# A change to a kernel

A Trainium2 kernel in Tile for eight cores. Each change is traced through the code before it is run; then its result is given, and at the end why.

## The inputs

From the reference program:

~~~python
D_MODEL = 1024
BATCH = 1
SEQ = 512
DEPTH = 1
HEAD_DIM = 64
N_HEADS_NSA = 8
N_KV_NSA = 2
GROUP_NSA = N_HEADS_NSA // N_KV_NSA
N_HEADS_FOX = 8
MIX_WIDTH = (N_HEADS_NSA + N_HEADS_FOX) * HEAD_DIM
NSA_Q_W = N_HEADS_NSA * HEAD_DIM
NSA_KV_W = N_KV_NSA * HEAD_DIM
FOX_W = N_HEADS_FOX * HEAD_DIM
PROJ_SIZES = (NSA_Q_W, NSA_KV_W, NSA_KV_W, NSA_KV_W, NSA_KV_W, NSA_KV_W, NSA_KV_W,
              3 * N_HEADS_NSA, FOX_W, FOX_W, FOX_W, N_HEADS_FOX)
IN_WIDTH = sum(PROJ_SIZES)
D_FF = 2816
D_PLE = 256
ROPE_THETA = 500000.0
ROT_DIM = HEAD_DIM // 4
CMP_BLOCK = 32
CMP_STRIDE = 16
CMP_HIDDEN = 256
SEL_BLOCK = 64
SEL_TOPK = 16
WINDOW = 512
NSA_Q_BLOCK = 32
FOX_Q_BLOCK = 128
FORCED_SCORE = 1e6
EPS = 1e-6
NEG = -1e30
kernel_name = 'hybrid_nsa_fox_macaron_ple'
~~~

The reference program's inputs, by name, type and shape, before any split over the cores:

~~~text
x: bfloat16 [1, 512, 1024]
p: bfloat16 [1, 1, 512, 256]
ffn1_norm: bfloat16 [1, 1024]
ffn1_wg: bfloat16 [1, 1024, 2816]
ffn1_wu: bfloat16 [1, 1024, 2816]
ffn1_wd: bfloat16 [1, 2816, 1024]
mix_norm: bfloat16 [1, 1024]
w_in: bfloat16 [1, 1024, 2848]
b_forget: bfloat16 [1, 8]
q_norm_nsa: bfloat16 [1, 64]
k_norm_cmp: bfloat16 [1, 64]
k_norm_slc: bfloat16 [1, 64]
k_norm_win: bfloat16 [1, 64]
cmp_pos_k: bfloat16 [1, 32, 64]
cmp_pos_v: bfloat16 [1, 32, 64]
cmp_k_w1: bfloat16 [1, 2048, 256]
cmp_k_w2: bfloat16 [1, 256, 64]
cmp_v_w1: bfloat16 [1, 2048, 256]
cmp_v_w2: bfloat16 [1, 256, 64]
q_norm_fox: bfloat16 [1, 64]
k_norm_fox: bfloat16 [1, 64]
out_norm_nsa: bfloat16 [1, 512]
out_norm_fox: bfloat16 [1, 512]
w_out: bfloat16 [1, 1024, 1024]
ffn2_norm: bfloat16 [1, 1024]
ffn2_wg: bfloat16 [1, 1024, 2816]
ffn2_wu: bfloat16 [1, 1024, 2816]
ffn2_wd: bfloat16 [1, 2816, 1024]
ple_gate_norm: bfloat16 [1, 1024]
ple_w_gate: bfloat16 [1, 1024, 1024]
ple_w_proj: bfloat16 [1, 256, 1024]
ple_norm: bfloat16 [1, 1024]
~~~

## The kernel

This version passes the check below. Parts that the changes do not touch are left out, as marked.

~~~python
import numpy as np
import ml_dtypes
import concourse.bass as bass
from concourse import mybir
BF = mybir.dt.bfloat16
F16 = mybir.dt.float16
F32 = mybir.dt.float32
I32 = mybir.dt.int32
AF = mybir.ActivationFunctionType
ALU = mybir.AluOpType
AX = mybir.AxisListType
GROUPS = [list(range(8))]
EPS = 1e-6
SCHEDULE = """
G2:PE:
G0:PE:
zs2:DVE:
t12:DVE:
sq2:ACT:
t22:POOL:
rc:PE:4
zs0:DVE:
# ... lines 23 to 38 left out
re2:ACT:
ss1:PE:0
G3:PE:
re0:ACT:
kku:DVE:
rl1:ACT:
qk2:DVE:
hk:PE:4
re1:ACT:
kvu:DVE:
vp1:PE:1
kvl:DVE:
hv:PE:
vv1:ACT:
# ... lines 53 to 203 left out
def input_shard_spec():
    c = ("core_a", "core_b", "hbm")
    return {
        "ffn1_wg": (None, None, c), "ffn1_wu": (None, None, c), "ffn1_wd": (None, c, None),
        "ffn2_wg": (None, None, c), "ffn2_wu": (None, None, c), "ffn2_wd": (None, c, None),
        "p": (None, None, c, None),
    }
# ... lines 211 to 236 left out
def kernel(tc, ins, outs):
    nc = tc.nc
    EN = mybir.EngineType
    V, A, P, T, S = nc.vector, nc.scalar, nc.gpsimd, nc.tensor, nc.sync
# ... lines 241 to 246 left out
    with tc.sbuf_pool(name="wp", bufs=1) as wp, tc.sbuf_pool(name="sp", bufs=1) as sp, \
# ... lines 248 to 250 left out
        def psum(shape, dt=F32, bank=None):
            if bank is None:
                bank = rot[0]
                rot[0] = (rot[0] + 1) % 8
            return pp.tile(shape, dt, name="ps", tag=f"ps{bank}")
        def mm(o, l, r, start, stop):
            return T.matmul(o, l, r, start=start, stop=stop)
        x_sb = sp.tile([128, 4, 1024], BF, name="x_sb", tag="xsb")
        xv = ins["x"][0].rearrange("(t p) c -> p t c", p=128)
        def load_x(ts):
            for t in ts:
                S.dma_start(out=x_sb[:, t, :], in_=xv[:, t, :])
        ident = wp.tile([128, 128], BF, name="idbs")
        gf1 = wp.tile([128, 8], BF, name="gc_f1")
        load_x((0,))
        S.dma_start(out=ident[:], in_=idb_d[:, :])
        S.dma_start(out=gf1[:], in_=ins["ffn1_norm"][0, :].rearrange("(t p) -> p t", p=128))
        load_x((1,))
        ident = ident[:]
        cb = wp.tile([128, cb_np.shape[1]], BF, name="cb")
        negid, ones, cmask, triu, blk, qident = [cb[:, i * 128:(i + 1) * 128] for i in range(6)]
        mcq = cb[:, 768:892]
        def load_ffn(nm, chunks, dma, between=None):
            wg = wp.tile([128, 8, 352], BF, name=nm + "g")
            wu = wp.tile([128, 8, 352], BF, name=nm + "u", tag="fu")
            wd = wp.tile([128, 3, 1024], BF, name=nm + "d", tag="fd")
# ... lines 277 to 288 left out
        f1 = load_ffn("ffn1", 4, S.dma_start, between=lambda: load_x((2, 3)))
        S.dma_start(out=cb[:], in_=cb_d[:, :])
        x64 = wp.tile([64, 1024], BF, name="x64")
        S.dma_start(out=x64[:], in_=ins["x"][0][bass.ds(pid * 64, 64), :])
        def gain_cols(nm, dma=S.dma_start):
            g = wp.tile([128, 8], BF, name="gc_" + nm)
            dma(out=g[:], in_=ins[nm][0, :].rearrange("(t p) -> p t", p=128))
            return g
        gmix = gain_cols("mix_norm")
        w = ins["w_in"][0]
        win = wp.tile([128, 8, 708], BF, name="win")
        def wpiece(col, src, n):
            S.dma_start(out=win[:, :, col:col + n], in_=src.rearrange("(t p) c -> p t c", p=128))
        def kvsrc(i):
            return w[:, 512 + i * 128:512 + (i + 1) * 128][:, bass.ds((pid // 4) * 64, 64)]
# ... lines 304 to 316 left out
        c16 = wp.tile([128, c16_np.shape[1]], F16, name="c16")
        S.dma_start(out=c16[:], in_=c16_d[:, :])
        id16, perm, shift, shiftp = c16[:, 0:128], c16[:, 128:256], c16[:, 256:320], c16[:, 320:384]
        cos2, sin2 = c16[:, 384:896], c16[:, 896:1408]
        w1t = wp.tile([128, 2, 16, 256], BF, name="w1t", tag="w1")
        w1 = {"k": w1t[:, 0], "v": w1t[:, 1]}
        w1v_ = {s: ins[f"cmp_{s}_w1"][0].rearrange("(j p) c -> p j c", p=128) for s in "kv"}
        S.dma_start(out=w1["k"][:, 0:8], in_=w1v_["k"][:, 0:8])
        posn = wp.tile([16, 2, 128], BF, name="posn")
        for si, s in enumerate("kv"):
            S.dma_start(out=posn[:, si, :], in_=ins[f"cmp_pos_{s}"][0].rearrange("(j a) d -> j (a d)", a=2))
        gh = wp.tile([128, 3], BF, name="gh")
# ... lines 329 to 332 left out
        gkc = wp.tile([32, 64], BF, name="gkc")
        S.dma_start(out=gkc[0:31, :], in_=ins["k_norm_cmp"][0, :].partition_broadcast(31))
        bfg = wp.tile([128, 1], BF, name="bfg")
        S.dma_start(out=bfg[:], in_=ins["b_forget"][0, bass.ds(pid, 1)].partition_broadcast(128))
        NOSYNC = mybir.DependencyInfo(mybir.DependencyClass.NoSync, mybir.DependencyReason.DATA)
        tables = {"cur": None, "users": []}
        def preload(name):
            i = A.preload_act_table_set(name)
            for u in tables["users"]:
                tc.add_manual_dep(i.ins, u.ins.name, NOSYNC, reason="act table order")
            tables["cur"], tables["users"] = i, []
        def act(o, i_, func, **kw):
            i = A.activation(o, i_, func, **kw)
            if tables["cur"] is not None:
                tc.add_manual_dep(i.ins, tables["cur"].ins.name, NOSYNC, reason="act table order")
            tables["users"].append(i)
            return i
        def bc(ap, axis, shape):
            return ap.unsqueeze(axis).broadcast_to(shape)
        one32 = wp.tile([1, 1], F32, name="one32")
        P.memset(one32[:], 1.0)
        eps_t = wp.tile([128, 1], F32, name="eps_t")
        P.memset(eps_t[:], EPS)
        xfl = wp.tile([128, 1], F32, name="xfl")
        P.memset(xfl[:], 1e-4)
        def rsqrt(v, scale, shape):
            tg = f"rq{shape[0]}_{shape[1]}"
            y = tp.tile(shape, F32, name="rqy", tag=tg)
            act(y[:], v, AF.Ln, bias=eps_t[0:shape[0], :], scale=scale)
            act(y[:], y[:], AF.Exp, scale=-0.5)
            return y
        def scaled_and_ss(hps, gain, mat, odt=F32, between=None):
            ss = psum([128, 64])
            hg = tp.tile([128, 8, 64], odt, name="hg", tag="hg" if odt == F32 else "hgb")
            sq = tp.tile([128, 512], BF, name="sq")
            for c, (h, d0, n) in enumerate(hps):
                A.activation(sq[:, d0 * 64:(d0 + n) * 64], h, AF.Square)
                V.tensor_tensor(hg[:, d0:d0 + n, :], h.rearrange("p (d t) -> p d t", d=n), bc(gain[:, d0:d0 + n], 2, [128, n, 64]), op=ALU.mult)
                for d in range(d0, d0 + n):
                    mm(ss[:], mat, sq[:, d * 64:(d + 1) * 64], d == 0, d == 7)
                if between:
                    between(c, hg)
            return hg, ss
        def normed(hps, gain, odt, nm, mat=None, scale=1.0 / 1024, parts=(8,)):
            hg, ss = scaled_and_ss(hps, gain, ones if mat is None else mat)
            R = rsqrt(ss[:], scale, [128, 64])
            res = []
            d = 0
            for i, n in enumerate(parts):
                a = sp.tile([128, n, 64], odt, name=f"{nm}_{i}")
                V.tensor_tensor(a[:], hg[:, d:d + n, :], bc(R[:], 1, [128, n, 64]), op=ALU.mult)
                res.append(a)
                d += n
            return res
        AGP = (2, 2, 4)
        def gather(a, nm, row=None):
            nch = len(a)
            recv = [sp.tile([128, 8, a[c].shape[1] * 64], a[0].dtype, name=f"{nm}r{c}", tag=f"ag{c}") for c in range(nch)]
            rr = [] if row is None else [sp.tile([128, 8, 64], F32, name="row" + nm, tag="R1")]
            al = recv + rr
            with tc.collective(replica_groups=GROUPS, shared_outs=[r[:] for r in al], sems=len(al)) as cc:
                incs = [cc.remote_dma_broadcast_einops(al[c][:], a[c][:].rearrange("p d t -> p (d t)") if c < nch else row,
                                                       remote_sem=cc.sems[c], repeat="R p f -> S p R f") for c in range(len(al))]
                for c in range(len(al)):
                    cc.wait_inc(cc.sems[c], incs[c], acquire=[al[c][:]])
            aT = [recv[c][:, :, i * 64:(i + 1) * 64] for c in range(nch) for i in range(a[c].shape[1])]
            return (aT, rr[0][:].rearrange("p r t -> p (r t)")) if rr else aT
        def gather_row(row):
            r = sp.tile([128, 8, 64], F32, name="row", tag="R1")
            with tc.collective(replica_groups=GROUPS, shared_outs=[r[:]], sems=1) as cc:
                inc = cc.remote_dma_broadcast_einops(r[:], row, remote_sem=cc.sems[0], repeat="R p f -> S p R f")
                cc.wait_inc(cc.sems[0], inc, acquire=[r[:]])
            return r[:].rearrange("p r t -> p (r t)")
        FT = [128, 128, 96]
        def ffn(rhs, wts, resid, nm, colR, hooks, banks, then=None):
            wg, wu, wd = wts
            hid = sp.tile([128, 3, 512], BF, name=nm + "hid", tag="hid")
# ... lines 410 to 423 left out
            def glu(*halves):
                st = []
                for ft, h in halves:
# ... lines 427 to 429 left out
                    gr, th, ur, sl = [tp.tile([128, 256], F32, name=n)[0:m, :] for n in ("gr", "thh", "ur", "slh")]
# ... lines 431 to 437 left out
                    R = R[0:m, cs]
                    def one(gr=gr, g=g, R=R, th=th):
                        V.tensor_tensor(gr, g, R, op=ALU.mult)
                        act(th, gr, AF.Tanh, scale=0.5)
# ... lines 442 to 501 left out
            sr3 = sp.tile([128, 4, 8, 64], BF, name=nm + "sr3", tag="wo")
            send = [sp.tile([128, 8, 2, 64], BF, name=f"{nm}s{c}", tag=f"snd{c}")[:] for c in range(3)]
            send += [sr3[:, k].unsqueeze(2) for k in range(2)]
            recv = [sp.tile([128, 8, 128], BF, name=f"{nm}v{c}", tag=f"rcv{c}")[:] for c in range(3)] + [sr3[:, 2], sr3[:, 3]]
            RC = [(0, 2), (2, 2), (4, 2), (6, 1), (7, 1)]
            def down(o, d, ft, cs=slice(0, 512)):
                m = FT[ft]
                mm(o, wd[0:m, ft, d * 128:(d + 1) * 128], hid[0:m, ft, cs], ft == 0, ft == 2)
            def evac(d, o, r0=0, n=8):
                eng = A.copy if d % 2 == 0 or (n < 8 and r0 == 0) else V.tensor_copy
                c, j = (d // 2, d % 2) if d < 6 else (d - 3, 0)
                eng(send[c][:, r0:r0 + n, j, :], o.rearrange("p (r t) -> p r t", r=n))
# ... lines 514 to 540 left out
            def reduce(c):
                d0, n = RC[c]
                o = d0 % 2 * 64
                for r in range(8):
                    mm(hs[d0 // 2][:, o:o + n * 64], qident, recv[c][:, r, :], False, r == 7 and o + n * 64 == 128)
            more = then[0] if then else []
            with tc.collective(replica_groups=GROUPS, shared_outs=recv + more, sems=5 + len(more)) as cc:
                incs = [cc.remote_dma_broadcast_einops(recv[c], send[c].rearrange("p r n t -> p r (n t)"),
                                                       remote_sem=cc.sems[c], rearrange="R p S f -> S p R f") for c in range(5)]
                for c in range(5):
                    cc.wait_inc(cc.sems[c], incs[c], acquire=[recv[c]])
                    if then:
                        reduce(c)
# ... lines 554 to 562 left out
        def hilo(hs, nm):
            hi = sp.tile([128, 512], BF, name=nm + "hi")
            lo = sp.tile([128, 512], BF, name=nm + "lo")
            for h, d0, n in hs:
                sl = slice(d0 * 64, (d0 + n) * 64)
                A.copy(hi[:, sl], h)
                V.tensor_tensor(lo[:, sl], h, hi[:, sl], op=ALU.subtract)
            return [hi, lo]
        preload("natural_log_exp_and_others")
        warm = wp.tile([128, 640], BF, name="warm")
        P.memset(warm[:, 0:512], 0.0)
        P.memset(warm[:, 512:640], 1.0)
        def heat(n, w=512, bank=None):
            o = psum([128, 512], bank=bank)
            for _ in range(n):
                mm(o[:, 0:w], warm[:, 0:128], warm[:, 0:w], True, True)
        gf1f = wp.tile([128, 8], F32, name="gf1f")
        P.tensor_copy(gf1f[:], gf1[:])
        heat(3)
        xT = sp.tile([128, 8, 512], BF, name="xT", tag="xT")
        ssx = sp.tile([128, 2], F32, name="ssx")
        ssx2 = sp.tile([128, 2], F32, name="ssx2")
        fbanks = {(0, 0): 5, (1, 0): 6, (2, 0): 7, (0, 1): 0, (1, 1): 3, (2, 1): 4,
                  "down": (1, 2, 5, 6, 7, 0, 3, 1, 2), "h": (5, 6, 7, 0)}
        def trans(ts=(0, 1), banks=((1, 2), (3, 4))):
# ... lines 588 to 600 left out
        def sumsq(t):
            junk = tp.tile([128, 1024], BF, name="junk", tag="sl")
            A.activation(junk[:], x_sb[:, t, :], AF.Square, accum_out=ssx[:, t:t + 1] if t < 2 else ssx2[:, t - 2:t - 1])
        def row01():
            sumsq(1)
            junk = tp.tile([128, 1024], BF, name="junkv", tag="hg")
# ... lines 607 to 611 left out
            rh = tp.tile([128, 2], BF, name="rh")
            rl = tp.tile([128, 2], F32, name="rl")
# ... lines 614 to 617 left out
        def trans23():
            rx = rsqrt(ssx2[:], 1.0 / 1024, [128, 2])
            preload("exp_and_others")
            for t in (2, 3):
                V.tensor_scalar(x_sb[:, t, :], x_sb[:, t, :], rx[:, t - 2:t - 1], None, op0=ALU.mult)
            trans((2, 3), ((1, 2), (3, 4)))
        drx = tp.tile([128, 2, 2, 128], BF, name="drx", tag="th")
        R1 = sp.tile([128, 256], F32, name="R1", tag="R1")
        def rowR():
            rp = psum([128, 256], bank=0)
            for k in range(2):
                mm(rp[:], warm[:, 512:640], drx[:, k].rearrange("p a b -> p (a b)"), k == 0, k == 1)
            A.copy(R1[:], rp[:])
        xs = {n: sp.tile([64, 1], F32, name="xs" + n) for n in ("s", "r")}
        gm = sp.tile([128, 8, 64], F32, name="gm")
        xinv = sp.tile([128, 64], F32, name="xinv")
        xd = sp.tile([64, 64], BF, name="xd")
        xps = []
        def xscale(step):
            if step == 0:
                junk = tp.tile([128, 1024], BF, name="junk", tag="sl")
# ... lines 639 to 645 left out
            else:
                xp = psum([128, 64], bank=4)
                mm(xp[:], ones[0:64, :], xd[:], True, True)
                xps.append(xp)
                V.tensor_tensor(gm[:], bc(xp[:], 1, [128, 8, 64]), bc(gmix[:], 2, [128, 8, 64]), op=ALU.mult)
        xo = sp.tile([128, 512], BF, name="xo")
        kcp = {k: sp.tile([128, 16, 32], BF, name="kcp" + k) for k in ("k", "v")}
        def own_x():
            pt = psum([128, 8, 64], BF, bank=4)
            for d in range(8):
                T.transpose(pt[:, d, :], x64[:, d * 128:(d + 1) * 128], ident[0:64, 0:64])
            A.copy(xo[:], pt[:].rearrange("p d t -> p (d t)"))
        def pos_cols():
            pp_ = psum([128, 2, 16], BF, bank=3)
            for si, s in enumerate("kv"):
                T.transpose(pp_[:, si, :], posn[:, si, :], ident[0:16, 0:16])
            for si, s in enumerate("kv"):
                V.tensor_copy(kcp[s][:, :, 31], pp_[:, si, :])
        sq1 = tp.tile([128, 512], BF, name="sq1", tag="sq")
        a1, incs1, ss1 = [], [], []
        aG = [sp.tile([128, 8, 128], F16, name=f"a1r{c}", tag=f"ag{c}") for c in range(4)]
        rowG = sp.tile([128, 8, 64], F32, name="rowa1", tag="R1")
        al1 = [r[:] for r in aG] + [rowG[:]]
        def send1(c, src, cc):
            incs1.append(cc.remote_dma_broadcast_einops(al1[c], src, remote_sem=cc.sems[5 + c], repeat="R p f -> S p R f"))
        def a1_piece(c, hc, cc):
            h, d0, n = hc
            if not c:
                ss1.append(psum([128, 64], bank=2))
            a = sp.tile([128, n, 64], F16, name=f"a1_{c}")
            V.tensor_tensor(a[:], h.rearrange("p (d t) -> p d t", d=n), gm[:, d0:d0 + n, :], op=ALU.mult)
            A.activation(sq1[:, d0 * 64:(d0 + n) * 64], h, AF.Square)
            a1.append(a)
            send1(c, a[:].rearrange("p d t -> p (d t)"), cc)
            if c:
                ss_part(c - 1)
        def ss_part(c):
            for d in (2 * c, 2 * c + 1):
                mm(ss1[0][:], ones, sq1[:, d * 64:(d + 1) * 64], d == 0, d == 7)
        def a1_row(cc):
            ss_part(3)
            Rh = rsqrt(ss1[0][:], 1.0 / 1024, [128, 64])
            V.tensor_tensor(Rh[:], Rh[:], xinv[:], op=ALU.mult)
            send1(4, Rh[:], cc)
            for c in range(5):
                cc.wait_inc(cc.sems[5 + c], incs1[c], acquire=[al1[c]])
        h1 = ffn([xT[:, d, :] for d in range(8)], f1, [xo], "f1", lambda h: None if h else R1, (trans, row01, trans23, rowR, own_x, xscale), fbanks,
                 (al1, a1_piece, a1_row))
        aT = [aG[d // 2][:, :, d % 2 * 64:(d % 2 + 1) * 64] for d in range(8)]
        Rrow = rowG[:].rearrange("p r t -> p (r t)")
        rot[0] = 4
        h1hl = [sp.tile([128, 512], BF, name="h1" + x) for x in ("hi", "lo")]
        for h, d0, n in h1:
            sl = slice(d0 * 64, (d0 + n) * 64)
            A.copy(h1hl[0][:, sl], h)
            V.tensor_tensor(h1hl[1][:, sl], h, h1hl[0][:, sl], op=ALU.subtract)
        cosA = wp.tile([128, 512], F16, name="cosA")
        sinA = wp.tile([128, 512], F16, name="sinA")
        P.tensor_copy(cosA[0:64, :], cos2[0:64, :])
        P.memset(cosA[64:128, :], 1.0)
        P.tensor_copy(sinA[0:64, :], sin2[0:64, :])
        P.memset(sinA[64:128, :], 0.0)
        ghf = sp.tile([128, 3], F32, name="ghf")
        P.tensor_scalar(ghf[:, 0:1], gh[:, 0:1], 0.125, None, op0=ALU.mult)
        P.tensor_copy(ghf[:, 1:2], gh[:, 1:2])
        P.memset(ghf[64:128, 2:3], 1.0)
        P.tensor_copy(ghf[0:64, 2:3], gh[0:64, 2:3])
        ctab = wp.tile([128, 3, 512], F16, name="ctab")
        stab = wp.tile([128, 3, 512], F16, name="stab")
        for g in range(3):
            V.tensor_scalar(ctab[:, g, :], (cosA[:] if g < 2 else cos2), ghf[:, g:g + 1], None, op0=ALU.mult)
            V.tensor_scalar(stab[:, g, :], (sinA[:] if g < 2 else sin2), ghf[:, g:g + 1], None, op0=ALU.mult)
        bfc = sp.tile([128, 1], F32, name="bfc")
        P.tensor_copy(bfc[:], bfg[:])
        vv = sp.tile([128, 4, 3, 65], BF, name="vv")
        P.memset(vv[:, :, :, 64:65], 1.0)
        vcm = sp.tile([128, 65], BF, name="vcm")
        P.memset(vcm[:], 1.0)
        pcz = sp.tile([128, 512], BF, name="pcz")
        qf = sp.tile([128, 512], F16, name="qf")
        kcmT = sp.tile([128, 31], F16, name="kcmT")
        qkT = [sp.tile([128, 512], F16, name=f"qkT{g}") for g in range(3)]
        kz = sp.tile([128, 512], F16, name="kz")
        for z in (pcz[:], qf[:], kcmT[:], qkT[2][64:128, :], kz[64:128, :]):
            P.memset(z, 0.0)
        P.memset(qf[0:3, :], 16.0)
        RB = (1, 2, 3, 5, 4, 6, 7, 0)
        G = [psum([128, 512], bank=RB[g]) for g in range(4)]
        def proj(g, d):
            return mm(G[g][:].rearrange("p (a b) -> p a b", a=8), win[:, d, g * 128:(g + 1) * 128], aT[d], d == 0, d == 7)
        for gs in ((0, 1, 2), (3,)):
            for d in range(4):
                for g in gs:
                    proj(g, d)
        aF = sp.tile([128, 8, 512], F16, name="aF", tag="xT")
        for d in range(8):
            P.tensor_copy(aF[:, d, :].rearrange("p (r t) -> p r t", r=8), aT[d])
        behind = V.tensor_copy(sp.tile([128, 8], BF, name="behind")[:], aT[7][:, :, 0])
        SYNC = mybir.DependencyInfo(mybir.DependencyClass.Sync, mybir.DependencyReason.DATA)
        def gated(**kw):
            i = S.dma_start(**kw)
            tc.add_manual_dep(i.ins, behind.ins.name, SYNC, reason="load behind the exchange")
            return i
        w2 = {}
        gated(out=w1["k"][:, 8:16], in_=w1v_["k"][:, 8:16])
        gated(out=w1["v"], in_=w1v_["v"])
        for s in ("k", "v"):
            w2[s] = wp.tile([128, 2, 64], BF, name="w2" + s)
            gated(out=w2[s][:], in_=ins[f"cmp_{s}_w2"][0].rearrange("(j p) c -> p j c", p=128))
        gout = wp.tile([128, 8], BF, name="gout")
        gated(out=gout[0:64, :], in_=ins["out_norm_nsa"][0, :].rearrange("(r p) -> p r", p=64))
        gated(out=gout[64:128, :], in_=ins["out_norm_fox"][0, :].rearrange("(r p) -> p r", p=64))
        wo = sp.tile([128, 8, 1024], BF, name="wo", tag="wo")
        gated(out=wo[0:64], in_=ins["w_out"][0][0:512, :].rearrange("(r p) c -> p r c", p=64))
        gated(out=wo[64:128], in_=ins["w_out"][0][512:1024, :].rearrange("(r p) c -> p r c", p=64))
        gf2 = gain_cols("ffn2_norm", gated)
        f2 = load_ffn("ffn2", 1, gated)
        gpl = gain_cols("ple_gate_norm", gated)
        gpn = gain_cols("ple_norm", gated)
        wpp = wp.tile([128, 2, 1024], BF, name="wpp")
        gated(out=wpp[:], in_=ins["ple_w_proj"][0].rearrange("(t p) c -> p t c", p=128))
        p64 = wp.tile([64, 256], BF, name="p64")
        gated(out=p64[:], in_=ins["p"][0, 0])
        def gatherb(eng, s, lo, hi, src, first):
            for half in range(2):
                v = src[lo:hi, :].rearrange("p (n j two) -> p j n two", two=2, j=8)
                dst = kcp[s][lo:hi, 8 * half:8 * half + 8, 0:31]
                if eng is None:
                    R = Rrow[lo:hi, :].rearrange("p (n j two) -> p j n two", two=2, j=8)
                    V.tensor_tensor(dst, v[:, :, half:half + 31, first], R[:, :, half:half + 31, first], op=ALU.mult)
                else:
                    eng(dst, v[:, :, half:half + 31, first])
        tasks = {}
        def task(name, eng, us, deps, fn, alloc=None, frees=(), ready=0.0, alt=None):
            tasks[name] = dict(name=name, eng=eng, us=us, deps=list(deps), fn=fn, alloc=alloc, frees=list(frees), seq=len(tasks), ready=ready, alt=alt)
        ps_ = {}
        sb_ = {}
        def pst(name, shape, dt=F32):
            ps_[name] = psum(shape, dt, bank=tasks[name]["bank"])
            return ps_[name]
        shared = {"R0": "snd1", "R1": "snd2", "R2": "rcv1", "zs0": "rcv2"}
        def sbt(name, shape, dt=F32):
            sb_[name] = sp.tile(shape, dt, name=name, **({"tag": shared[name]} if name in shared else {}))
            return sb_[name]
        MMC = 0.000513
        def cp(name):
            return A.copy if tasks[name]["eng"] == "ACT" else V.tensor_copy
        for g in range(4):
            def f_g(g=g):
                for d in range(4, 8):
                    proj(g, d)
            task(f"G{g}", "PE", 1.05, [], f_g)
            if g == 3:
                break
            def f_zs(g=g):
                V.tensor_tensor(sbt(f"zs{g}", [128, 512], F16)[:], G[g][:], Rrow, op=ALU.mult)
            task(f"zs{g}", "DVE", 0.6, [f"G{g}"], f_zs, frees=[f"G{g}"])
            for nm, dt, tab in (("sq", BF, None), ("t1", F16, ctab), ("t2", F16, stab)):
                def f_m(g=g, nm=nm, dt=dt, tab=tab):
                    z = sb_[f"zs{g}"]
                    o = sbt(f"{nm}{g}", [128, 512], dt)
                    if tasks[f"{nm}{g}"]["eng"] == "ACT":
                        A.activation(o[:], z[:], AF.Square)
                    else:
                        (P if tasks[f"{nm}{g}"]["eng"] == "POOL" else V).tensor_tensor(o[:], z[:], z[:] if tab is None else tab[:, g, :], op=ALU.mult)
                task(f"{nm}{g}", "DVE", 0.335, [f"zs{g}"], f_m, alt=("ACT", 0.52) if tab is None else ("POOL", 1.4))
            def f_ss(g=g):
                mm(pst(f"ss{g}", [128, 512])[:], blk, sb_[f"sq{g}"][:], True, True)
            task(f"ss{g}", "PE", 0.27, [f"sq{g}"], f_ss, alloc="M")
            def f_ro(g=g):
                o = pst(f"ro{g}", [128, 512])
                mm(o[:], id16, sb_[f"t1{g}"][:], True, False)
                mm(o[:], perm, sb_[f"t2{g}"][:], False, True)
            task(f"ro{g}", "PE", 0.53, [f"t1{g}", f"t2{g}"], f_ro, alloc="M")
            def f_rl(g=g):
                act(sbt(f"R{g}", [128, 512])[:], ps_[f"ss{g}"][:], AF.Ln, bias=eps_t[:], scale=1.0 / 64)
            task(f"rl{g}", "ACT", 0.57, [f"ss{g}"], f_rl, frees=[f"ss{g}"])
            def f_re(g=g):
                act(sb_[f"R{g}"][:], sb_[f"R{g}"][:], AF.Exp, scale=-0.5)
            task(f"re{g}", "ACT", 0.52, [f"rl{g}"], f_re)
            def f_qk(g=g):
                m = 128 if g < 2 else 64
                V.tensor_tensor(qkT[g][0:m, :], ps_[f"ro{g}"][0:m, :], sb_[f"R{g}"][0:m, :], op=ALU.mult)
            task(f"qk{g}", "DVE", 0.6, [f"re{g}", f"ro{g}"], f_qk, frees=[f"ro{g}"])
        task("kzs", "DVE", 0.26, ["qk1"], lambda: (P if tasks["kzs"]["eng"] == "POOL" else V).tensor_copy(kz[0:64, :], qkT[1][0:64, :]), alt=("POOL", 0.55))
        task("qfz", "POOL", 0.55, ["qk0"], lambda: (P if tasks["qfz"]["eng"] == "POOL" else V).tensor_copy(qf[64:128, :], qkT[0][64:128, :]), alt=("DVE", 0.26))
        task("kfz", "POOL", 0.35, ["kzs"], lambda: P.memset(qkT[1][0:64, :], 0.0))
        def f_lo():
            o = pst("lo", [64, 512])
            mm(o[:], shift, sb_["t12"][:], True, False)
            mm(o[:], shiftp, sb_["t22"][:], False, True)
        task("lo", "PE", 0.72, ["t12", "t22"], f_lo, alloc="M")
        task("kku", "ACT", 0.52, ["ro2"], lambda: gatherb(cp("kku"), "k", 64, 128, ps_["ro2"], 1), frees=["ro2"], alt=("DVE", 0.65))
        task("kkl", "DVE", 0.65, ["lo"], lambda: gatherb(cp("kkl"), "k", 0, 64, ps_["lo"], 0), frees=["lo"], alt=("ACT", 0.52))
        task("kvu", "DVE", 0.65, ["G3"], lambda: gatherb(None, "v", 64, 128, G[3], 1), frees=["G3"])
        task("kvl", "DVE", 0.65, ["G3"], lambda: gatherb(None, "v", 0, 64, G[3], 0), frees=["G3"])
        def f_rc():
            o = pst("rc", [128, 4])
            for t in range(4):
                mm(o[:, t:t + 1], Rrow[0:1, t * 128:(t + 1) * 128], one32[0:1, :], True, True)
        task("rc", "PE", 0.4, [], f_rc, alloc="M")
        task("rcol", "DVE", 0.07, ["rc"], lambda: V.tensor_copy(sbt("rcol", [128, 4])[:], ps_["rc"][:]), frees=["rc"])
        gafl = sp.tile([128, 4, 4], F32, name="gafl")
        for c in range(2):
            def f_vp(c=c):
                z = pst(f"vp{c}", [128, 2, 196])
                for i in range(2):
                    t = 2 * c + i
                    for d in range(8):
                        mm(z[:, i, :], aF[:, d, t * 128:(t + 1) * 128], win[:, d, 512:708], d == 0, d == 7)
            task(f"vp{c}", "PE", 1.68, [], f_vp, alloc="M", ready=5.0)
            def f_gf(c=c):
                V.tensor_tensor(gafl[:, 2 * c:2 * c + 2, :], ps_[f"vp{c}"][:, :, 192:196], bc(sb_["rcol"][:, 2 * c:2 * c + 2], 2, [128, 2, 4]), op=ALU.mult)
            task(f"gf{c}", "DVE", 0.08, [f"vp{c}", "rcol"], f_gf, frees=[f"vp{c}"])
            def f_vv(c=c):
                for i in range(2):
                    t = 2 * c + i
                    A.activation(vv[:, t, :, 0:64], ps_[f"vp{c}"][:, i, 0:192].rearrange("p (a b) -> p a b", a=3), AF.Copy, scale=sb_["rcol"][:, t:t + 1])
            task(f"vv{c}", "ACT", 0.6, [f"vp{c}", "rcol"], f_vv, frees=[f"vp{c}"])
        def split3(x, nm, dt=BF):
            c3 = sbt(nm, [128, 4, 3], dt)
            res = sp.tile([128, 4], F32, name=nm + "r")
            P.tensor_copy(c3[:, :, 0], x)
            P.tensor_tensor(res[:], x, c3[:, :, 0], op=ALU.subtract)
            P.tensor_copy(c3[:, :, 1], res[:])
            P.tensor_tensor(c3[:, :, 2], res[:], c3[:, :, 1], op=ALU.subtract)
# ... lines 872 to 878 left out
        def f_cps():
            cps = pst("cps", [128, 4, 3])
            nl3 = sb_["nl3"]
            mm(cps[:], triu, nl3[:], True, False)
            for t in range(3):
                mm(cps[:, t + 1:4, :], ones, bc(nl3[:, t, :], 1, [128, 3 - t, 3]), False, t == 2)
        task("cps", "PE", 0.1, ["nl3"], f_cps, alloc="M")
        task("ncol", "DVE", 0.08, ["cps"], lambda: V.tensor_reduce(sbt("ncol", [128, 4])[:], ps_["cps"][:], axis=AX.X, op=ALU.add), frees=["cps"])
        task("c3", "POOL", 1.1, ["ncol"], lambda: (P.tensor_scalar(sb_["ncol"][:], sb_["ncol"][:], 1.0 / 16, None, op0=ALU.mult), split3(sb_["ncol"][:], "c3", F16)))
        def f_crp():
            o = pst("crp", [128, 4, 128], F16)
            for t in range(4):
                T.transpose(o[0:3, t, :], sb_["c3"][:, t, :], id16)
        task("crp", "PE", 0.46, ["c3"], f_crp, alloc="M")
        task("crow", "DVE", 0.33, ["crp", "kfz"], lambda: cp("crow")(qkT[1][0:3, :], ps_["crp"][0:3].rearrange("p a b -> p (a b)")), frees=["crp"], alt=("ACT", 0.48))
        def sigm(nm, src, shape, us, deps, frees=()):
            task(nm + "0", "DVE", us, deps, lambda: V.tensor_scalar(sbt(nm, shape)[:], src(), -40.0, None, op0=ALU.max), frees=frees)
            task(nm + "1", "ACT", us, [nm + "0"], lambda: act(sb_[nm][:], sb_[nm][:], AF.Exp, scale=-1.0))
            task(nm + "2", "ACT", us, [nm + "1"], lambda: act(sb_[nm][:], sb_[nm][:], AF.Ln, bias=1.0))
            task(nm + "3", "ACT", us, [nm + "2"], lambda: act(sb_[nm][:], sb_[nm][:], AF.Exp, scale=-1.0))
        sigm("sg", lambda: gafl[:, :, 0:3], [128, 4, 3], 0.1, ["gf0", "gf1"])
        nmx = sp.tile([128, 3, 4], F32, name="nmx")
        prs = sp.tile([128, 3, 1280], BF, name="prs", tag="xsb")
        pqs = [sp.tile([128, 1280], BF, name=f"pqs{k}", tag=tg) for k, tg in enumerate(("snd0", "rcv0", "hid"))]
        oab = sp.tile([128, 4, 2, 64], BF, name="oab")
        acc = sp.tile([128, 4, 64], F32, name="oacc")
# ... lines 905 to 909 left out
        OFF = [0, 128, 384, 768]
        merged = []
        def merge_tasks(u, dep):
            O = lambda: ps_["O" + u]
# ... lines 914 to 918 left out
            task("m1" + u, "DVE", 0.07, [dep], lambda: V.tensor_scalar(sbt("rc" + u, [128, 4])[:], O()[:, :, 64], 1e-30, None, op0=ALU.max))
            task("m2" + u, "DVE", 0.09, ["m1" + u], lambda: V.reciprocal(sb_["rc" + u][:], sb_["rc" + u][:]))
            task("m3" + u, "DVE", 0.07, ["m2" + u, "sg3"], lambda: V.tensor_tensor(sb_["rc" + u][:], sb_["sg"][:, :, k], sb_["rc" + u][:], op=ALU.mult))
            def f4():
                merged.append(u)
                r = bc(sb_["rc" + u][:], 2, [128, 4, 64])
                if len(merged) == 1:
                    V.tensor_tensor(acc[:], O()[:, :, 0:64], r, op=ALU.mult)
                else:
                    t2 = tp.tile([128, 4, 64], F32, name="t2m")
                    V.tensor_tensor(t2[:], O()[:, :, 0:64], r, op=ALU.mult)
                    if len(merged) == 2:
                        P.tensor_tensor(acc[:], acc[:], t2[:], op=ALU.add)
                    else:
                        V.tensor_tensor(oab[:, :, 0, :], acc[:], t2[:], op=ALU.add)
            task("m4" + u, "DVE", 0.5, ["m3" + u], f4, frees=["O" + u])
        for u in "swf":
            ui = units[u][2]
            for i in range(4):
# ... lines 938 to 941 left out
                def fA(u=u, i=i, n=n, key=key):
                    qT, kT, ui = units[u]
                    z = pst("A" + key, [128, 512])
                    mm(z[:, 0:n], qT[:, i * 128:(i + 1) * 128], kT[:, 0:n], True, False)
                    mm(z[:, n - 128:n], ident, cmask, False, True)
                task("A" + key, "PE", (n + 128) * MMC, ["qfz" if u == "f" else "qk0", {"s": "kzs", "w": "qk2", "f": "kfz"}[u]] + (["crow"] if u == "f" else []), fA, alloc="S")
                def fr(i=i, n=n, key=key, ui=ui):
                    V.tensor_reduce(nmx[:, ui, i:i + 1], ps_["A" + key][:, 0:n], axis=AX.X, op=ALU.max, negate=True)
                task("r" + key, "DVE", 0.067 + n * 0.00104, ["A" + key], fr)
                def fB(i=i, n=n, key=key, ui=ui, pr=pr):
                    act(pr, ps_["A" + key][:, 0:n], AF.Exp, bias=nmx[:, ui, i:i + 1])
                task("B" + key, "ACT", 0.145 + n * 0.000826, ["r" + key], fB, frees=["A" + key])
                def fC(i=i, key=key, pr=pr):
                    o = pst("C" + key, [128, 512], BF)
                    for j in range(i + 1):
                        T.transpose(o[:, j * 128:(j + 1) * 128], pr[:, j * 128:(j + 1) * 128], ident)
                task("C" + key, "PE", 0.067 * (i + 1), ["B" + key], fC, alloc="T")
                def fc(n=n, key=key, pq=pq):
                    cp("c" + key)(pq, ps_["C" + key][:, 0:n])
                task("c" + key, "DVE", 0.067 + n * 0.00052, ["C" + key], fc, frees=["C" + key], alt=("ACT", 0.05 + n * 0.00085))
                def fD(u=u, i=i, ui=ui, pq=pq):
                    if i == 0:
                        pst("O" + u, [128, 4, 65])
                    for j in range(i + 1):
                        mm(ps_["O" + u][:, i, :], pq[:, j * 128:(j + 1) * 128], vv[:, j, ui, :], j == 0, j == i)
                dn = "O" + u if i == 0 else "D" + key
                task(dn, "PE", 0.035 * (i + 1), ["c" + key, "vv0"] + (["vv1"] if i > 1 else []) + ([] if i == 0 else ["O" + u if i == 1 else f"D{u}{i - 1}"]), fD, alloc="O" if i == 0 else None)
            merge_tasks(u, f"D{u}3")
        for si, s in enumerate("kv"):
            def f_h(si=si, s=s):
                if si == 0:
                    pst("hk", [128, 4, 32])
                for m in range(2):
                    for j in range(16):
                        mm(ps_["hk"][:, si * 2 + m, :], w1[s][:, j, m * 128:(m + 1) * 128], kcp[s][:, j, :], j == 0, j == 15)
            task("h" + s, "PE", 0.8, [f"k{s}u", f"k{s}l"] + (["hk"] if si else []), f_h, alloc=None if si else "M", ready=(3.0, 6.3)[si])
        def f_hb():
            posb = sp.tile([128, 4, 1], F32, name="posb")
            V.tensor_copy(posb[:], ps_["hk"][:, :, 31:32])
            V.tensor_tensor(sbt("hb", [128, 4, 31])[:], ps_["hk"][:, :, 0:31], posb[:].broadcast_to([128, 4, 31]), op=ALU.add)
            gated(out=wp_late(), in_=ins["ple_w_gate"][0].rearrange("(t p) c -> p t c", p=128))
        wpg = []
        def wp_late():
            wpg.append(wp.tile([128, 8, 1024], BF, name="wpg", tag="w1"))
            return wpg[0][:]
        task("hb", "DVE", 0.4, ["hk", "hv"], f_hb, frees=["hk"])
        sigm("ht", lambda: sb_["hb"][:], [128, 4, 31], 0.2, ["hb"])
        task("hs", "POOL", 0.4, ["ht3"], lambda: P.tensor_tensor(sbt("hs", [128, 4, 31], BF)[:], sb_["ht"][:], sb_["hb"][:], op=ALU.mult))
        def f_cv():
            o = pst("cv", [32, 2, 64])
            for si, s in enumerate("kv"):
                for m in range(2):
                    mm(o[0:31, si, :], sb_["hs"][:, si * 2 + m, :], w2[s][:, m, :], m == 0, m == 1)
        task("cv", "PE", 0.35, ["hs"], f_cv, alloc="M")
        task("vcm", "ACT", 0.1, ["cv"], lambda: A.copy(vcm[0:31, 0:64], ps_["cv"][0:31, 1, :]), frees=["cv"])
        def f_kj():
            A.activation(sbt("kj", [32, 64])[0:31, :], ps_["cv"][0:31, 0, :], AF.Square, accum_out=sbt("ks", [32, 1])[0:31, :])
        task("kj", "ACT", 0.2, ["cv"], f_kj)
        task("kr1", "ACT", 0.19, ["kj"], lambda: act(sbt("kr", [32, 1])[0:31, :], sb_["ks"][0:31, :], AF.Ln, bias=eps_t[0:31, :], scale=1.0 / 64))
        task("kr2", "ACT", 0.1, ["kr1"], lambda: act(sb_["kr"][0:31, :], sb_["kr"][0:31, :], AF.Exp, scale=-0.5))
        task("kcn", "DVE", 0.2, ["kr2"], lambda: V.scalar_tensor_tensor(sbt("kcn", [32, 64], F16)[0:31, :], ps_["cv"][0:31, 0, :], sb_["kr"][0:31, :], gkc[0:31, :], op0=ALU.mult, op1=ALU.mult), frees=["cv"])
        task("kt", "PE", 0.25, ["kcn"], lambda: T.transpose(pst("kt", [64, 32], F16)[:, 0:31], sb_["kcn"][0:31, :], id16[0:31, 0:31]), alloc="M")
        task("ktc", "DVE", 0.08, ["kt"], lambda: V.tensor_copy(kcmT[0:64, :], ps_["kt"][:, 0:31]), frees=["kt"])
        def f_sc():
            sc = pst("sc", [128, 4, 31])
            mm(sc[:].rearrange("p a b -> p (a b)"), ident, mcq, True, False)
            for i in range(4):
                mm(sc[:, i, :], qkT[0][:, i * 128:(i + 1) * 128], kcmT[:], False, i == 3)
        task("sc", "PE", 0.2, ["ktc", "qk0"], f_sc, alloc="M")
        task("mx1", "DVE", 0.19, ["sc"], lambda: V.tensor_reduce(sbt("mxc", [128, 4, 1])[:].rearrange("p a b -> p (a b)"), ps_["sc"][:], axis=AX.X, op=ALU.max))
        task("mx2", "DVE", 0.07, ["mx1"], lambda: V.tensor_scalar(sb_["mxc"][:], sb_["mxc"][:], -1e29, None, op0=ALU.max))
        task("xc", "DVE", 0.2, ["mx2"], lambda: V.tensor_tensor(sbt("xc", [128, 4, 31])[:], ps_["sc"][:], sb_["mxc"][:].broadcast_to([128, 4, 31]), op=ALU.subtract), frees=["sc"])
        task("pcn", "ACT", 0.2, ["xc"], lambda: act(sbt("pcn", [128, 4, 31], BF)[:], sb_["xc"][:], AF.Exp))
        def f_ptc():
            o = pst("ptc", [32, 512], BF)
            for i in range(4):
                T.transpose(o[0:31, i * 128:(i + 1) * 128], sb_["pcn"][:, i, :], ident)
        task("ptc", "PE", 0.46, ["pcn"], f_ptc, alloc="M")
        task("pcc", "DVE", 0.33, ["ptc"], lambda: cp("pcc")(pcz[0:31, :], ps_["ptc"][0:31, :]), frees=["ptc"], alt=("ACT", 0.48))
        def f_oc():
            o = pst("Oc", [128, 4, 65])
            for i in range(4):
                mm(o[:, i, :], pcz[:, i * 128:(i + 1) * 128], vcm[:], True, True)
        task("Oc", "PE", 0.22, ["pcc", "vcm"], f_oc, alloc="O")
        merge_tasks("c", "Oc")
        for item in SCHEDULE.split():
            n, eng, bank = item.split(":")
            if n in tasks:
                assert eng == tasks[n]["eng"] or eng == tasks[n]["alt"][0]
                tasks[n]["eng"] = eng
                tasks[n]["bank"] = RB[int(bank)] if bank else None
        pTt = sp.tile([128, 2, 64], BF, name="pTt")
        last = max(k for k, x in enumerate(SCHEDULE.split()) if x[0] == "H")
# ... lines 1035 to 1049 left out
        oT = sp.tile([128, 8, 64], BF, name="oT")
# ... lines 1051 to 1056 left out
        gpnh = sp.tile([128, 8], F32, name="gpnh")
# ... lines 1058 to 1060 left out
        om = sp.tile([128, 8, 64], BF, name="om")
        with tc.collective(replica_groups=GROUPS, shared_outs=[om[:]], sems=1) as cc:
            inc = cc.remote_dma_broadcast_einops(om[:], oT[:], remote_sem=cc.sems[0], rearrange="R p S f -> S p R f")
            cc.wait_inc(cc.sems[0], inc, acquire=[om[:]])
        mhg, mss = scaled_and_ss([(om[:].rearrange("p a b -> p (a b)"), 0, 8)], gout, blk)
        Rm = rsqrt(mss[:], 1.0 / 512, [128, 64])
        Re = rsqrt(ess[:], 1.0 / 1024, [128, 64])
        mx = []
        for k in range(2):
            mx.append(sp.tile([128, 4, 64], F16, name=f"mx{k}"))
            V.tensor_tensor(mx[k][:], mhg[:, 4 * k:4 * k + 4, :], bc(Rm[:], 1, [128, 4, 64]), op=ALU.mult)
        e = sp.tile([128, 8, 64], F32, name="e_0")
        heat(5, bank=3)
        h2, a2 = [], []
        ss2 = psum([128, 64], bank=7)
        sq2 = tp.tile([128, 512], BF, name="sq")
        def ss_add(c):
            h, d0, n = h2[c]
            for d in range(d0, d0 + n):
                mm(ss2[:], ones, sq2[:, d * 64:(d + 1) * 64], d == 0, d == 7)
        d0 = 0
        for c, n in enumerate(AGP):
# ... lines 1083 to 1090 left out
            a = sp.tile([128, n, 64], BF, name=f"a2_{c}")
# ... lines 1092 to 1099 left out
        def send_row():
            ss_add(2)
            R2 = rsqrt(ss2[:], 1.0 / 1024, [128, 64])
            R2row.append(gather_row(R2[:]))
            h2hl.extend(hilo(h2, "h2"))
            V.tensor_tensor(e[:], ehg[:], bc(Re[:], 1, [128, 8, 64]), op=ALU.mult)
# ... lines 1106 to 1109 left out
        CH = [(0, 1), (1, 1), (2, 2), (4, 2), (6, 2)]
# ... lines 1111 to 1121 left out
        def zr(c):
            n = CH[c][1]
            z = sp.tile([128, n, 64], F32, name=f"zr{c}")
            V.tensor_tensor(z[:], zgs[c][:], bc(R3[:], 1, [128, n, 64]), op=ALU.mult)
            act(z[:], z[:], AF.Tanh, scale=0.5)
            E1.append(z)
        oss = [sp.tile([64, n * 128], BF, name=f"os{c}") for c, (d0, n) in enumerate(CH)]
        ges = {}
        def ge(c):
            d0, n = CH[c]
            ges[c] = tp.tile([128, n, 64], F32, name=f"ge{n}")
            V.scalar_tensor_tensor(ges[c][:], E1[c][:], 1.0, e[:, d0:d0 + n, :], op0=ALU.add, op1=ALU.mult)
        def fin(c):
            d0, n = CH[c]
            of = tp.tile([128, n * 64], BF, name=f"of{n}")
            o = d0 % 2 * 64
            V.tensor_tensor(of[:], ges[c][:].rearrange("p a b -> p (a b)"), h3[d0 // 2][0][:, o:o + n * 64], op=ALU.add)
            pt = psum([64, n, 128], BF, bank=(6, 7, 5, 6, 7)[c])
            for d in range(n):
                T.transpose(pt[:, d, :], of[:, d * 64:(d + 1) * 64], ident)
            A.copy(oss[c][:], pt[:].rearrange("p a b -> p (a b)"))
        for f, c in ((zr, 0), (zr, 1), (zr, 2), (zr, 3), (ge, 0), (ge, 1), (fin, 0), (fin, 1), (zr, 4), (ge, 2), (fin, 2), (ge, 3), (fin, 3), (ge, 4), (fin, 4)):
            f(c)
        ogt = [sp.tile([64, 8, 256], BF, name=f"og{k}", tag=("snd0", "rcv0", "xsb", "ag2")[k]) for k in range(4)]
        ogs = [ogt[d0 // 2][:, :, d0 % 2 * 128:(d0 % 2 + n) * 128] for d0, n in CH]
        nc_ = len(CH)
        with tc.collective(replica_groups=GROUPS, shared_outs=ogs, sems=nc_) as cc:
            incs = [cc.remote_dma_broadcast_einops(ogs[c], oss[c][:], remote_sem=cc.sems[c], repeat="R p f -> S p R f") for c in range(nc_)]
            for c in range(nc_):
                cc.wait_inc(cc.sems[c], incs[c], acquire=[ogs[c]])
        for k in range(4):
            S.dma_start(out=outr[:, :, k * 256:(k + 1) * 256], in_=ogt[k][:])
~~~

## The check

Each version is built for the chip and then run in the instruction-level simulator with its race detector on. The run must end, and the outputs must be finite and agree with the reference within bounds. A version can fail by a data race, a semaphore race, a deadlock, NaN or inf, wrong values, a read of memory that it has not written, or a refusal by the build. The simulator fills memory that was never written with NaN and refuses most reads of bytes that still belong to an earlier tile. Tile gives a tile its slot at its first write; tiles of one tag take their slots in the order in which the code first writes them, while other ready work may be reordered; a deadlock over slots is found when the kernel is built.

## Change 1, to the kernel above

~~~diff
--- before.py
+++ after.py
@@ -12,6 +12,10 @@
 GROUPS = [list(range(8))]
 EPS = 1e-6
 SCHEDULE = """
+Ga2:PE:
+Ga0:PE:
+Ga1:PE:
+Ga3:PE:
 G2:PE:
 G0:PE:
 zs2:DVE:
@@ -656,18 +660,37 @@
                 T.transpose(pt[:, d, :], x64[:, d * 128:(d + 1) * 128], ident[0:64, 0:64])
             A.copy(xo[:], pt[:].rearrange("p d t -> p (d t)"))
         def pos_cols():
-            pp_ = psum([128, 2, 16], BF, bank=3)
+            pp_ = psum([128, 2, 16], BF, bank=4)
             for si, s in enumerate("kv"):
                 T.transpose(pp_[:, si, :], posn[:, si, :], ident[0:16, 0:16])
             for si, s in enumerate("kv"):
                 V.tensor_copy(kcp[s][:, :, 31], pp_[:, si, :])
+        cosA = wp.tile([128, 512], F16, name="cosA")
+        sinA = wp.tile([128, 512], F16, name="sinA")
+        P.tensor_copy(cosA[0:64, :], cos2[0:64, :])
+        P.memset(cosA[64:128, :], 1.0)
+        P.tensor_copy(sinA[0:64, :], sin2[0:64, :])
+        P.memset(sinA[64:128, :], 0.0)
+        ghf = sp.tile([128, 3], F32, name="ghf")
+        P.memset(ghf[64:128, 2:3], 1.0)
+        ctab = wp.tile([128, 3, 512], F16, name="ctab")
+        stab = wp.tile([128, 3, 512], F16, name="stab")
+        def table(n):
+            if n == 0:
+                V.tensor_scalar(ghf[:, 0:1], gh[:, 0:1], 0.125, None, op0=ALU.mult)
+                V.tensor_copy(ghf[:, 1:2], gh[:, 1:2])
+                V.tensor_copy(ghf[0:64, 2:3], gh[0:64, 2:3])
+            g = (2, 0, 1)[n // 2]
+            dst, src = ((ctab, cosA[:] if g < 2 else cos2), (stab, sinA[:] if g < 2 else sin2))[n % 2]
+            V.tensor_scalar(dst[:, g, :], src, ghf[:, g:g + 1], None, op0=ALU.mult)
         sq1 = tp.tile([128, 512], BF, name="sq1", tag="sq")
-        a1, incs1, ss1 = [], [], []
-        aG = [sp.tile([128, 8, 128], F16, name=f"a1r{c}", tag=f"ag{c}") for c in range(4)]
+        a1, incs1, ss1, behind = [], [], [], []
+        aG = [sp.tile([128, 2, 8, 64], F16, name=f"a1r{c}", tag=f"ag{c}") for c in range(4)]
         rowG = sp.tile([128, 8, 64], F32, name="rowa1", tag="R1")
         al1 = [r[:] for r in aG] + [rowG[:]]
         def send1(c, src, cc):
-            incs1.append(cc.remote_dma_broadcast_einops(al1[c], src, remote_sem=cc.sems[5 + c], repeat="R p f -> S p R f"))
+            pat = "R p d t -> S p d R t" if c < 4 else "R p f -> S p R f"
+            incs1.append(cc.remote_dma_broadcast_einops(al1[c], src, remote_sem=cc.sems[5 + c], repeat=pat))
         def a1_piece(c, hc, cc):
             h, d0, n = hc
             if not c:
@@ -675,8 +698,10 @@
             a = sp.tile([128, n, 64], F16, name=f"a1_{c}")
             V.tensor_tensor(a[:], h.rearrange("p (d t) -> p d t", d=n), gm[:, d0:d0 + n, :], op=ALU.mult)
             A.activation(sq1[:, d0 * 64:(d0 + n) * 64], h, AF.Square)
+            for n in ((), (0, 1), (2,), (3, 4))[c]:
+                table(n)
             a1.append(a)
-            send1(c, a[:].rearrange("p d t -> p (d t)"), cc)
+            send1(c, a[:], cc)
             if c:
                 ss_part(c - 1)
         def ss_part(c):
@@ -689,9 +714,11 @@
             send1(4, Rh[:], cc)
             for c in range(5):
                 cc.wait_inc(cc.sems[5 + c], incs1[c], acquire=[al1[c]])
+            behind.append(V.tensor_copy(sp.tile([128, 8], BF, name="behind")[:], aG[2][:, 0, :, 0]))
+            table(5)
         h1 = ffn([xT[:, d, :] for d in range(8)], f1, [xo], "f1", lambda h: None if h else R1, (trans, row01, trans23, rowR, own_x, xscale), fbanks,
                  (al1, a1_piece, a1_row))
-        aT = [aG[d // 2][:, :, d % 2 * 64:(d % 2 + 1) * 64] for d in range(8)]
+        aT = [aG[d // 2][:, d % 2].rearrange("p r t -> p (r t)") for d in range(8)]
         Rrow = rowG[:].rearrange("p r t -> p (r t)")
         rot[0] = 4
         h1hl = [sp.tile([128, 512], BF, name="h1" + x) for x in ("hi", "lo")]
@@ -699,22 +726,6 @@
             sl = slice(d0 * 64, (d0 + n) * 64)
             A.copy(h1hl[0][:, sl], h)
             V.tensor_tensor(h1hl[1][:, sl], h, h1hl[0][:, sl], op=ALU.subtract)
-        cosA = wp.tile([128, 512], F16, name="cosA")
-        sinA = wp.tile([128, 512], F16, name="sinA")
-        P.tensor_copy(cosA[0:64, :], cos2[0:64, :])
-        P.memset(cosA[64:128, :], 1.0)
-        P.tensor_copy(sinA[0:64, :], sin2[0:64, :])
-        P.memset(sinA[64:128, :], 0.0)
-        ghf = sp.tile([128, 3], F32, name="ghf")
-        P.tensor_scalar(ghf[:, 0:1], gh[:, 0:1], 0.125, None, op0=ALU.mult)
-        P.tensor_copy(ghf[:, 1:2], gh[:, 1:2])
-        P.memset(ghf[64:128, 2:3], 1.0)
-        P.tensor_copy(ghf[0:64, 2:3], gh[0:64, 2:3])
-        ctab = wp.tile([128, 3, 512], F16, name="ctab")
-        stab = wp.tile([128, 3, 512], F16, name="stab")
-        for g in range(3):
-            V.tensor_scalar(ctab[:, g, :], (cosA[:] if g < 2 else cos2), ghf[:, g:g + 1], None, op0=ALU.mult)
-            V.tensor_scalar(stab[:, g, :], (sinA[:] if g < 2 else sin2), ghf[:, g:g + 1], None, op0=ALU.mult)
         bfc = sp.tile([128, 1], F32, name="bfc")
         P.tensor_copy(bfc[:], bfg[:])
         vv = sp.tile([128, 4, 3, 65], BF, name="vv")
@@ -732,19 +743,11 @@
         RB = (1, 2, 3, 5, 4, 6, 7, 0)
         G = [psum([128, 512], bank=RB[g]) for g in range(4)]
         def proj(g, d):
-            return mm(G[g][:].rearrange("p (a b) -> p a b", a=8), win[:, d, g * 128:(g + 1) * 128], aT[d], d == 0, d == 7)
-        for gs in ((0, 1, 2), (3,)):
-            for d in range(4):
-                for g in gs:
-                    proj(g, d)
-        aF = sp.tile([128, 8, 512], F16, name="aF", tag="xT")
-        for d in range(8):
-            P.tensor_copy(aF[:, d, :].rearrange("p (r t) -> p r t", r=8), aT[d])
-        behind = V.tensor_copy(sp.tile([128, 8], BF, name="behind")[:], aT[7][:, :, 0])
+            return mm(G[g][:], win[:, d, g * 128:(g + 1) * 128], aT[d], d == 0, d == 7)
         SYNC = mybir.DependencyInfo(mybir.DependencyClass.Sync, mybir.DependencyReason.DATA)
         def gated(**kw):
             i = S.dma_start(**kw)
-            tc.add_manual_dep(i.ins, behind.ins.name, SYNC, reason="load behind the exchange")
+            tc.add_manual_dep(i.ins, behind[0].ins.name, SYNC, reason="load behind the exchange")
             return i
         w2 = {}
         gated(out=w1["k"][:, 8:16], in_=w1v_["k"][:, 8:16])
@@ -794,12 +797,16 @@
             def f_g(g=g):
                 for d in range(4, 8):
                     proj(g, d)
-            task(f"G{g}", "PE", 1.05, [], f_g)
+            def f_ga(g=g):
+                for d in range(4):
+                    proj(g, d)
+            task(f"Ga{g}", "PE", 1.05, [], f_ga, ready=1.5 if g == 3 else 0.0)
+            task(f"G{g}", "PE", 1.05, [f"Ga{g}"], f_g, ready=1.3)
             if g == 3:
                 break
             def f_zs(g=g):
                 V.tensor_tensor(sbt(f"zs{g}", [128, 512], F16)[:], G[g][:], Rrow, op=ALU.mult)
-            task(f"zs{g}", "DVE", 0.6, [f"G{g}"], f_zs, frees=[f"G{g}"])
+            task(f"zs{g}", "DVE", 0.6, [f"G{g}"], f_zs, frees=[f"G{g}"], ready=2.6)
             for nm, dt, tab in (("sq", BF, None), ("t1", F16, ctab), ("t2", F16, stab)):
                 def f_m(g=g, nm=nm, dt=dt, tab=tab):
                     z = sb_[f"zs{g}"]
@@ -837,13 +844,13 @@
         task("lo", "PE", 0.72, ["t12", "t22"], f_lo, alloc="M")
         task("kku", "ACT", 0.52, ["ro2"], lambda: gatherb(cp("kku"), "k", 64, 128, ps_["ro2"], 1), frees=["ro2"], alt=("DVE", 0.65))
         task("kkl", "DVE", 0.65, ["lo"], lambda: gatherb(cp("kkl"), "k", 0, 64, ps_["lo"], 0), frees=["lo"], alt=("ACT", 0.52))
-        task("kvu", "DVE", 0.65, ["G3"], lambda: gatherb(None, "v", 64, 128, G[3], 1), frees=["G3"])
-        task("kvl", "DVE", 0.65, ["G3"], lambda: gatherb(None, "v", 0, 64, G[3], 0), frees=["G3"])
+        task("kvu", "DVE", 0.65, ["G3"], lambda: gatherb(None, "v", 64, 128, G[3], 1), frees=["G3"], ready=2.6)
+        task("kvl", "DVE", 0.65, ["G3"], lambda: gatherb(None, "v", 0, 64, G[3], 0), frees=["G3"], ready=2.6)
         def f_rc():
             o = pst("rc", [128, 4])
             for t in range(4):
                 mm(o[:, t:t + 1], Rrow[0:1, t * 128:(t + 1) * 128], one32[0:1, :], True, True)
-        task("rc", "PE", 0.4, [], f_rc, alloc="M")
+        task("rc", "PE", 0.4, [], f_rc, alloc="M", ready=2.6)
         task("rcol", "DVE", 0.07, ["rc"], lambda: V.tensor_copy(sbt("rcol", [128, 4])[:], ps_["rc"][:]), frees=["rc"])
         gafl = sp.tile([128, 4, 4], F32, name="gafl")
         for c in range(2):
@@ -852,8 +859,8 @@
                 for i in range(2):
                     t = 2 * c + i
                     for d in range(8):
-                        mm(z[:, i, :], aF[:, d, t * 128:(t + 1) * 128], win[:, d, 512:708], d == 0, d == 7)
-            task(f"vp{c}", "PE", 1.68, [], f_vp, alloc="M", ready=5.0)
+                        mm(z[:, i, :], aT[d][:, t * 128:(t + 1) * 128], win[:, d, 512:708], d == 0, d == 7)
+            task(f"vp{c}", "PE", 1.68, [], f_vp, alloc="M", ready=1.3)
             def f_gf(c=c):
                 V.tensor_tensor(gafl[:, 2 * c:2 * c + 2, :], ps_[f"vp{c}"][:, :, 192:196], bc(sb_["rcol"][:, 2 * c:2 * c + 2], 2, [128, 2, 4]), op=ALU.mult)
             task(f"gf{c}", "DVE", 0.08, [f"vp{c}", "rcol"], f_gf, frees=[f"vp{c}"])
@@ -974,7 +981,7 @@
                 for m in range(2):
                     for j in range(16):
                         mm(ps_["hk"][:, si * 2 + m, :], w1[s][:, j, m * 128:(m + 1) * 128], kcp[s][:, j, :], j == 0, j == 15)
-            task("h" + s, "PE", 0.8, [f"k{s}u", f"k{s}l"] + (["hk"] if si else []), f_h, alloc=None if si else "M", ready=(3.0, 6.3)[si])
+            task("h" + s, "PE", 0.8, [f"k{s}u", f"k{s}l"] + (["hk"] if si else []), f_h, alloc=None if si else "M", ready=(6.0, 9.2)[si])
         def f_hb():
             posb = sp.tile([128, 4, 1], F32, name="posb")
             V.tensor_copy(posb[:], ps_["hk"][:, :, 31:32])
~~~

### Trace

1. Hunks, in order.
- SCHEDULE gains `Ga2`, `Ga0`, `Ga1`, `Ga3`, all on PE with no bank field.
- `pos_cols` moves from tag `ps3` to `ps4`.
- `cosA`, `sinA`, `ghf`, `ctab`, `stab` are created before the first `ffn` call. `table(n)` fills the tables, and three small `ghf` writes go from Pool to Vector.
- `aG` becomes `[128, 2, 8, 64]`, and `send1` uses a four-axis pattern for c < 4.
- `a1_piece` calls `table` and sends `a[:]` unflattened.
- `a1_row` gains `behind` and `table(5)`.
- `aT` becomes a flat `[128, 512]` view; the old table block goes.
- `proj` writes `G[g][:]` whole. The early projection loop, `aF` and the old `behind` go, and `gated` uses `behind[0]`.
- Tasks `Ga{g}` are added. `G{g}` depends on them, and some `ready` numbers change.
- `f_vp` reads `aT`, not `aF`.

2. SCHEDULE and Ga tasks. Is each new item accepted? The loop unpacks `n, eng, bank`; `Ga2:PE:` gives "Ga2", "PE", "". The assertion holds because the task engine is "PE", so `alt=None` is never indexed. The bank becomes None, and `f_ga` never calls `pst`. All four Ga items precede `G2`, so each `G{g}` follows its half. The emission loop (lines 1035 to 1049) is left out. `ready` is only stored in the printed code.

3. Accumulation in the G banks. `RB[0..3]` is 1, 2, 3, 5. `f_ga` runs d = 0..3 with start at d = 0; `f_g` runs d = 4..7 with stop at d = 7. For g = 2: Ga2 d = 0 clears bank 3's bits, d = 1..3 add, then G2's d = 4..7 add. Ga0, Ga1 and Ga3 come between but write banks 1, 2 and 5. The Trainium skill's PSUM page says a starting matmul clears only its own bank and quadrants, so no partial sum is lost. Each output is 512 fp32, exactly one bank.

Could vp1, at `RB[1]` = bank 2, break into G[1]? Both carry tag `ps2`; vp1's first write waits for the release of G[1], after zs1. G1 and zs1 do not depend on vp1.

4. `pos_cols` in bank 4. The tile is `[128, 2, 16]` BF, 64 bytes per partition. The transposes write 16 elements each at byte offsets 0 and 32, so even runs start on 4-byte boundaries. Other printed users of `ps4` are the gate bank `(2, 1): 4`, `own_x`, `xp` and `rc`. Same-tag tiles take the slot in turn. The call to `pos_cols` is not in the printed lines, so its place among these cannot be fixed. Its inputs are `posn` and `ident`, which depend on nothing from bank 4, so its inputs give no cycle. The lines that fill `xinv` are also unseen.

5. Table coverage. `((), (0, 1), (2,), (3, 4))[c]` for c = 0..3, then `table(5)`.
- n = 0, 1 give g = 2: `ctab` from `cos2`, `stab` from `sin2`.
- n = 2, 3 give g = 0, from `cosA` and `sinA`.
- n = 4, 5 give g = 1.
All six slices are written once, before t1 and t2 read them.

Is `ghf` whole? At n = 0 columns 0 and 1 are written on 128 rows and column 2 on rows 0..63; Pool's memset fills rows 64..127 of column 2. Both precede the first table read in program order, and Tile adds the cross-engine waits. `cos2` comes from the earlier `c16` load, and `cosA` has both halves written. A Pool wait for that load cannot form a cycle, since the load depends on nothing from Pool.

Operands are SBUF with a `[128, 1]` F32 scalar, all starting at partition 0. The DVE warning on stale same-engine scalar reads applies from `ghf` to `table`; Tile generates the semaphore for the tracked dependence.

6. Name shadowing in `a1_piece`. `for n in (...)` overwrites the `n` taken from `hc`. After the loop only `a`, `c` and `cc` are used; the last uses of the width, `gm[:, d0:d0 + n, :]` and `sq1[...]`, precede it. This closes.

7. Exchange layout. For c = 0..3 the source `a` is `[128, 2, 64]` and the destination `[128, 2, 8, 64]`. The pattern `R p d t -> S p d R t` places sender R's chunk d at `[p, d, R, t]`. `aT[d]` takes `[:, d % 2]` and merges r and t: strides 64 and 1, so 512 contiguous elements. For d = 0, 3 and 7 these are aG[0] row 0, aG[1] row 1 and aG[3] row 1. Token r*64+t is in the same order as the old copy into `aF`.

Bytes per partition stay 2048, so each sender still delivers all its data and the increment variable still comes from the call. The c = 4 row keeps the old pattern. Runs are 128 bytes: slower, not wrong. Acceptance of the four-axis pattern is builder behaviour not printed.

8. Removing `aF`. `f_vp` uses `aT[d][:, t*128:(t+1)*128]` as F16 stationary, with dtype and shape unchanged. For t = 3 this is columns 384..511, inside 512. The two groups in `z` start one after the other: i = 1 starts after i = 0 stops, and a start clears bits, not data. The printed next users of `ag{c}` are `gather`, if called, and `ogt`, both far downstream of attention, so neither vp0 nor vp1 can be waiting for them.

9. `behind` inside the collective. It reads `aG[2][:, 0, :, 0]`, an `[128, 8]` view, after the wait with `acquire=[al1[c]]` for c = 2. `reduce(c)` already reads received buffers inside the same context. `a1_row` fills the list during `ffn`, before `gated` indexes it.

Does the earlier gate expose anything? `wo` shares tag "wo" with `sr3`, which holds send[3], send[4], recv[3] and recv[4]. The old gate, chunk 3, implied that every peer had reduced columns 6 and 7 and therefore received those sends. Chunk 2 implies only columns 4 and 5. So protection for the `wo` load now rests on slot release: `sr3` is released after all its accessors, including the sends as sources and the `reduce` reads. The remote sends are tracked instructions naming `send[c]`, so the load waits for them if their completion is tracked as for any DMA. The Trainium skill does not say how a remote send's source is released; a gap there would be a data race.

10. Space. `aF` shared tag "xT" with `xT` at the same 8 KiB, and the tables only move. No new growth appears.

11. Weighing. The arithmetic, table coverage, bank use and views close. The riskiest access is the `wo` load over `sr3` behind the earlier gate; the tag line `tag="wo"` and its release over all accessors close it under Tile's tracking. Next come the unseen place of `pos_cols` on `ps4` and the four-axis pattern. The forecast is a pass, with a data race as the main alternative.

Verdict before the run: it passes the check (chance of passing: 73 in 100).

### Result

The version passed the check.

## Why change 1 passed

A near version failed with a data race:

~~~text
concourse.bass_interp.WorkerRaceCondition: Worker process crashed during simulation: 1 (exit code 1), 2 (exit code 1), 3 (exit code 1), 4 (exit code 1), 5 (exit code 1), 6 (exit code 1), 7 (exit code 1), 8 (exit code 1)
Worker 1 raised bass_rust.RaceCondition: Multi-core race on a1r2_211: prior op issued by core 7, current op issued by core 0 (detected on core 0)
READ(a1r2_211) without proper synchronization with prior op WRITE(a1r2_211) that updates collective_7_88 to 2, but this READ only waited on collective_7_88 >= 0.
[cut]
~~~

From that version to this one:

~~~diff
--- before.py
+++ after.py
@@ -713,8 +713,8 @@
             V.tensor_tensor(Rh[:], Rh[:], xinv[:], op=ALU.mult)
             send1(4, Rh[:], cc)
+            for c in range(5):
+                cc.wait_inc(cc.sems[5 + c], incs1[c], acquire=[al1[c]])
             behind.append(V.tensor_copy(sp.tile([128, 8], BF, name="behind")[:], aG[2][:, 0, :, 0]))
             table(5)
-            for c in range(5):
-                cc.wait_inc(cc.sems[5 + c], incs1[c], acquire=[al1[c]])
         h1 = ffn([xT[:, d, :] for d in range(8)], f1, [xo], "f1", lambda h: None if h else R1, (trans, row01, trans23, rowR, own_x, xscale), fbanks,
                  (al1, a1_piece, a1_row))
~~~

The easiest place to break is the new early gate: `behind.append(V.tensor_copy(...[:], aG[2][:, 0, :, 0]))` reads, inside `a1_row`, a buffer that all peers push into. What keeps it right is that it stands after `cc.wait_inc(cc.sems[5 + c], incs1[c], acquire=[al1[c]])`. A settled fact of the tools decides the case: `wait_inc` executes nothing by default; it declares the coming count, and of the reads and writes of the acquired buffers only later ones wait for it. So the read of `aG[2]` waits for the peers' increments on its slot.

The near version had the same copy and the same waits, with the loop below the copy. The read was then recorded before any count was declared for `aG[2]`. The message says so: a READ of `a1r2_211` against core 7's WRITE that updates `collective_7_88` to 2, while the READ "only waited on collective_7_88 >= 0". The differing lines move the loop above the copy.

`proj` and `f_vp` also read `aG`, but are issued after `ffn` returns, behind the waits in either order. The rest holds as printed: the six `ctab`/`stab` slices are each written once, and the `[128, 2, 8, 64]` layout makes `aT[d]` 512 contiguous elements.

On a chip. No chip run of this version is shown, and a pass in the simulator leaves that open.

The trace in hindsight. The forecast was right. Step 9 decides it: it places the read of `aG[2][:, 0, :, 0]` "after the wait with `acquire=[al1[c]]` for c = 2". Step 11 nevertheless ranks the `wo` load as riskiest, so the access that the near run exposes was closed but not weighed.

Step 4 is false in its list: "Other printed users of `ps4` are the gate bank `(2, 1): 4`, `own_x`, `xp` and `rc`". `hk:PE:4` also gives `RB[4]` = 4, and `trans` has bank 4 among its banks `((1, 2), (3, 4))`.

The pass settles for the check that the four-axis pattern is accepted and that neither `pos_cols` on bank 4 nor the `wo` load fails. Step 4 rested on left-out lines; steps 7 and 9 left builder or release behaviour open.

To carry over. When a read of a remotely written buffer is moved into the collective that fills it, check that it stands below the `wait_inc` whose `acquire=` names that buffer, because only accesses after that declaration wait for the count.
